# A change to a kernel

A Trainium2 kernel in raw Bass. Each change is traced through the code before it is run; then its result is given, and at the end why.

## The inputs

From the reference program:

~~~python
D_MODEL = 1024
BATCH = 1
SEQ = 512
DEPTH = 2
S5_WIDTH = D_MODEL // 2
S5_GROUP_CH = 16
S5_GROUPS = S5_WIDTH // S5_GROUP_CH
S5_STATE = 64
LRU_WIDTH = D_MODEL // 2
LRU_BLOCKS = 8
LRU_BLOCK_DIM = LRU_WIDTH // LRU_BLOCKS
CONV_WIDTH = 4
RG_C = 8.0
EVEN_IN = S5_WIDTH + 2 * LRU_WIDTH
EVEN_OUT = S5_WIDTH + LRU_WIDTH
MLA_HEADS = 8
Q_LORA = 384
KV_LORA = 256
NOPE_DIM = 128
ROPE_DIM = 64
V_DIM = 128
QK_DIM = NOPE_DIM + ROPE_DIM
MLA_IN = Q_LORA + KV_LORA + ROPE_DIM
ROPE_THETA = 10000.0
Q_BLOCK = 128
N_GROUPS = 8
EXPERTS_PER_GROUP = 8
N_EXPERTS = N_GROUPS * EXPERTS_PER_GROUP
TOP_K = 2
D_EXPERT = 256
MOE_BLOCK = 128
N_EVEN = (DEPTH + 1) // 2
N_ODD = DEPTH // 2
RMS_EPS = 1e-6
NEG_INF = -1e30
kernel_name = "hybrid_s5_rglru_mla_hmoe"
~~~

The reference program's inputs, by name, type and shape:

~~~text
x: float32 [1, 512, 1024]
positions: int32 [1, 512]
ev_norm: float32 [1, 1024]
ev_w_in: float32 [1, 1024, 1536]
s5_lambda_re: float32 [1, 32, 64]
s5_lambda_im: float32 [1, 32, 64]
s5_log_dt: float32 [1, 32]
s5_b_re: float32 [1, 32, 64, 16]
s5_b_im: float32 [1, 32, 64, 16]
s5_c_re: float32 [1, 32, 16, 64]
s5_c_im: float32 [1, 32, 16, 64]
s5_d: float32 [1, 32, 16]
s5_glu_w: float32 [1, 512, 512]
s5_glu_b: float32 [1, 512]
lru_conv_w: float32 [1, 4, 512]
lru_conv_b: float32 [1, 512]
lru_wa: float32 [1, 8, 64, 64]
lru_ba: float32 [1, 512]
lru_wi: float32 [1, 8, 64, 64]
lru_bi: float32 [1, 512]
lru_lambda: float32 [1, 512]
ev_w_out: float32 [1, 1024, 1024]
od_norm: float32 [1, 1024]
mla_w_in: float32 [1, 1024, 704]
mla_cq_norm: float32 [1, 384]
mla_ckv_norm: float32 [1, 256]
mla_w_uq: float32 [1, 384, 1536]
mla_w_ukv: float32 [1, 256, 2048]
mla_q_norm: float32 [1, 192]
mla_k_norm: float32 [1, 192]
mla_w_o: float32 [1, 1024, 1024]
ffn_norm: float32 [2, 1024]
moe_w_group: float32 [2, 1024, 8]
moe_b_group: float32 [2, 8]
moe_w_expert: float32 [2, 1024, 64]
moe_b_expert: float32 [2, 64]
moe_w1: float32 [2, 64, 1024, 256]
moe_w3: float32 [2, 64, 1024, 256]
moe_w2: float32 [2, 64, 256, 1024]
~~~

## The kernel

This version passes the check below. Parts that the changes do not touch are left out, as marked.

~~~python
import math
import concourse.bass as bass
from concourse import mybir
from contextlib import ExitStack
import numpy as np
F32 = mybir.dt.float32
I32 = mybir.dt.int32
ALU = mybir.AluOpType
ACT = mybir.ActivationFunctionType
AX = mybir.AxisListType
P = 128
D = 1024
T = 512
TC = T // P
KC = D // P
W5 = 512
MT = W5 // P
NS5 = 16
LC = 4
NC = T // LC
H = 8
QL, KVL, NOPE, ROPE, VD = 384, 256, 128, 64, 128
# ... lines 23 to 25 left out
NG, EG = 8, 8
NE = NG * EG
DE = 256
FC = DE // P
CAP = 64
QUART = CAP // 4
OVMAX = 2 * T // CAP - 1
NBLK = NE + OVMAX + 1
PAIR = 2 * CAP
NPAIR = NE // 2
EPS = 1e-6
ROUND = 12582912.0
TWO_PI = 2.0 * math.pi
PI_1 = 6.28125
# ... lines 40 to 45 stand in the diff
C_END = 1216
def shape_constants():
    c = np.zeros((P, C_END), np.float32)
    r = np.arange(P)
    c[:, C_ID:C_ID + P] = np.eye(P)
    c[:, C_UP:C_UP + P] = r[:, None] < r[None, :]
    c[:, C_ONE:C_ONE + P] = 1.0
    c[:, C_ID2:C_ID2 + CAP] = np.eye(CAP)[r % CAP]
    c[:, C_MASK:C_MASK + P] = np.where(r[None, :] <= r[:, None], 0.0, -1e30)
    c[:, C_T:C_T + T] = np.arange(T)
    c[:, C_E:C_E + NE] = np.arange(NE) * CAP
    c[:, C_I:C_I + 16] = np.arange(16)
# ... lines 58 to 64 stand in the diff
    with ctx:
        def sb(name, shape, dt=F32):
            return ctx.enter_context(nc.sbuf_tensor(name, shape, dt))
        def sem(name):
            return ctx.enter_context(nc.semaphore(name))
        ring = [sb(f"ring{b}", [P, 3, KC * DE]) for b in range(RING)]
        x = sb("x", [P, TC, D])
        rega = sb("region_a", [P, TC * D])
        regb = sb("region_b", [P, KC * T])
        wbuf = sb("wbuf", [P, 2 * KC * 512])
# ... lines 75 to 81 stand in the diff
        used = sb("used", [1, NE], I32)
        ps = ctx.enter_context(nc.psum_tensor("ps", [P, 8, 512], F32))
        ident = con[:, C_ID:C_ID + P]
        tri = con[:, C_UP:C_UP + P]
        ones = con[:, C_ONE:C_ONE + P]
        id2 = con[:, C_ID2:C_ID2 + CAP]
        mask = con[:, C_MASK:C_MASK + P]
        tcount = con[:, C_T:C_T + T]
        spot = [0]
# ... lines 91 to 97 stand in the diff
        ssq, root, rstd = small(4), small(4), small(4)
        h = rega[:, :].rearrange("p (c d) -> p c d", c=TC)
        hT = regb[:, :].rearrange("p (k t) -> p k t", k=KC)
        r2 = ring[2][:, :, :].rearrange("p a b -> p (a b)")
        r3 = ring[3][:, :, :].rearrange("p a b -> p (a b)")
        r1 = ring[1][:, :, :].rearrange("p a b -> p (a b)")
        hrow = [nc.dram_tensor(f"hrow{l}", [T, D], F32, kind="Internal").ap() for l in range(2)]
# ... lines 105 to 108 left out
        s_h = sem("s_h")
        s_tr = sem("s_tr")
        s_eva, s_evv = sem("s_eva"), sem("s_evv")
        s_eps = sem("s_eps")
        s_bar = sem("s_bar")
        s_v = sem("s_v")
# ... lines 115 to 120 left out
        def vlink(ins):
            chain["v"] += 1
            ins.then_inc(s_v, 1)
            nc.vector.wait_ge(s_v, chain["v"])
# ... lines 125 to 130 left out
            ins.then_inc(s_a, 1)
            nc.scalar.wait_ge(s_a, chain["a"])
        def barrier(eng, n):
# ... lines 134 to 144 stand in the diff
                S.activation(junk[n], x[:, c, :], ACT.Square, accum_out=ssq[:, c:c + 1]).then_inc(s_ssq, 1)
                S.wait_ge(s_ssq, TC * n + c + 1)
                S.activation(root[:, c:c + 1], ssq[:, c:c + 1], ACT.Sqrt, bias=eps, scale=1.0 / D)\
                    .then_inc(s_root, 1)
        def norm_scalar(n):
# ... lines 150 to 156 stand in the diff
            if c == 0:
# ... lines 158 to 175 stand in the diff
        HC = T * NS5 // LC // 2
        def by_group(v):
# ... lines 178 to 191 left out
        pa, pb = extra[:, 0:2048], extra[:, 2048:4096]
        pc, pd = rega[:, 0:2048], rega[:, 2048:4096]
# ... lines 194 to 196 left out
        xT = r3[:, 2048:2048 + MT * XW].rearrange("p (m t) -> p m t", m=MT)
        lruw = r3[:, 4108:4620].rearrange("p (a m n) -> p a m n", a=2, m=MT)
        xfT = [r3[:, m * T:(m + 1) * T] for m in range(MT)]
        rT = r1[:, 0:2048].rearrange("p (m t) -> p m t", m=MT)
        iT = r1[:, 2048:4096].rearrange("p (m t) -> p m t", m=MT)
# ... lines 202 to 208 stand in the diff
        pw = [small(16 * (LC + 1)).rearrange("p (s j) -> p s j", s=NS5) for _ in range(2)]
        dskip = small(16)
        eye32 = small(32)
        chp = small(MT * 10)
# ... lines 213 to 246 left out
        s_yb = sem("s_yb")
        s_op = sem("s_op")
# ... lines 249 to 255 stand in the diff
            TE.wait_ge(s_ev_x[0], 16)
            hs = hT.rearrange("p k (c i) -> p k i c", i=LC)
            for i in range(LC):
                for k in range(KC):
# ... lines 260 to 363 left out
            for n in range(8):
                if n >= 4:
                    TE.wait_ge(s_xr, n - 3)
# ... lines 367 to 370 left out
                last.then_inc(s_op, 1)
        def outproj_tensor(lhs):
            for n in range(8):
                if n < 2:
                    TE.wait_ge(s_wb[n], 32)
# ... lines 376 to 393 stand in the diff
        def even_scalar():
            S.wait_ge(s_prm, 1)
            S.activation(s5q[1], s5q[2], ACT.Exp).then_inc(s_pra, 1)
            S.activation(mag4, s5q[2], ACT.Exp, scale=float(LC)).then_inc(s_pra, 1)
# ... lines 398 to 419 left out
            for n in range(2 * MT):
                S.wait_ge(s_s5p, UTE + n + 1)
                S.activation(wb[n // MT][:, (n % MT) * T:(n % MT + 1) * T], ps[:, ((4, 0)[n // MT] + n % MT), :],
                             ACT.Copy).then_inc(s_s5e, 1)
# ... lines 424 to 435 left out
            for m in range(MT):
                S.wait_ge(s_conv, MT)
                S.activation(xT[:, m, 0:T], rT[:, m, :], ACT.Exp, scale=cl[:, m:m + 1]).then_inc(s_ab, 1)
# ... lines 439 to 455 left out
        def toep_out(q, bank):
            S.wait_ge(s_s5p, TT + q + 1)
            src = ps[:, bank, :].rearrange("p (s n) -> p s n", s=4)
# ... lines 459 to 462 left out
        def lru_out(m):
# ... lines 464 to 466 left out
            S.activation(xT[:, m, 3:3 + T], ps[:, 4 + m, :], ACT.Copy).then_inc(s_pje, 1)
        def tt(o, p, q, op):
            vlink(V.tensor_tensor(o, p, q, op))
        def ts(o, p, s1, op1, s2=None, op2=None):
            if s2 is None:
                vlink(V.tensor_scalar(o, p, s1, None, op1))
            else:
                vlink(V.tensor_scalar(o, p, s1, s2, op1, op2))
        def stt(o, p, s, q, op1, op2):
            vlink(V.scalar_tensor_tensor(o, p, s, q, op1, op2))
        rho_hi, rho_lo, mag4 = s5q[12], s5q[13], s5q[14]
        def even_vector_rates():
# ... lines 479 to 494 left out
            V.nop().then_inc(s_prm, 1)
# ... lines 496 to 502 left out
        def even_vector():
# ... lines 504 to 556 left out
            for dst, (p1, p2, op) in ((bd[0], (pwr, pwi, ALU.subtract)), (bd[1], (pwi, pwr, ALU.add))):
                for i in range(LC):
                    V.tensor_tensor(bt4[0][:, :, i, :], qr, up(p1, LC - 1 - i), ALU.mult)
                    ins = V.tensor_tensor(bt4[1][:, :, i, :], qi_, up(p2, LC - 1 - i), ALU.mult)
# ... lines 561 to 577 left out
            def conv(m):
# ... lines 579 to 582 left out
                for j in range(3):
                    ins = V.scalar_tensor_tensor(xfT[m], xT[:, m, j:j + T], convw[j][:, m:m + 1], xfT[m],
# ... lines 585 to 641 left out
        def even_gpsimd():
# ... lines 643 to 683 left out
            for i in range(LC):
                r = slice(32 * i, 32 * i + 32)
                ins = G.tensor_tensor(toep[r, :, 32 * i:32 * i + 32], toep[r, :, 32 * i:32 * i + 32], dg[r, :, :], ALU.add)
# ... lines 687 to 703 left out
        rows = [r1[:, 2560:6144], r3[:, 0:3584]]
# ... lines 705 to 760 left out
        def odd_tensor():
# ... lines 762 to 772 left out
            for u, (kind, c, n) in enumerate(UNITS):
# ... lines 774 to 790 left out
                else:
                    if n == 0:
                        TE.wait_ge(s_qn, c + 1)
                    for j in range(4):
                        if n < 2:
                            src = qi[c % 2][:, 4 * n + j, 0:NOPE]
                        elif n < 4:
                            src = ki[c % 2][:, 4 * (n - 2) + j, :]
                        else:
                            src = rp[c % 2][:, 8 * (n - 4) + 2 * j:8 * (n - 4) + 2 * j + 2, :]\
# ... lines 801 to 847 left out
        def odd_scalar():
# ... lines 849 to 868 left out
            for kind, c, n in UNITS:
# ... lines 870 to 892 left out
                src = bank.rearrange("p (h t) -> p h t", h=4)
# ... lines 894 to 896 left out
                elif n < 4:
                    S.activation(kTn[:, 4 * (n - 2):4 * (n - 2) + 4, cc], src, ACT.Copy, scale=gnk).then_inc(s_qa, 1)
                else:
                    S.activation((qTr, kTr)[n - 4][:, :, cc], src, ACT.Copy).then_inc(s_qa, 1)
            for n in range(H * TC + 2):
# ... lines 902 to 909 left out
                if m >= 0:
# ... lines 911 to 914 left out
                    S.activation(pT[m % 2][:, 0:nk], ps[:, 3 + m % 2, 0:nk], ACT.Copy).then_inc(s_pte, 1)
        def odd_vector():
# ... lines 917 to 925 left out
            V.nop().then_inc(s_ang, 1)
# ... lines 927 to 929 left out
            for c in range(TC):
# ... lines 931 to 935 left out
                V.nop().then_inc(s_cn, 1)
            for c in range(TC):
# ... lines 938 to 942 left out
                V.nop().then_inc(s_hs, 1)
                for n in range(4):
                    u = unit("kv", c, n)
                    V.wait_ge(s_q, u + 1)
                    src = ps[:, u % 8, :].rearrange("p (h d) -> p h d", h=2)
                    V.tensor_copy(k_[:, 2 * n:2 * n + 2, :], src[:, :, 0:NOPE])
                    V.tensor_copy(vbuf[:, c, 2 * n * VD:(2 * n + 2) * VD].rearrange("p (h d) -> p h d", h=2),
                                  src[:, :, NOPE:NOPE + VD]).then_inc(s_qv, 1)
                V.wait_ge(s_hsq, 3 * c + 2)
                vlink(V.reduce_sum(hss[:, 8:16], sq[:, 0:H * NOPE].rearrange("p (h d) -> p h d", h=H), AX.X))
                V.nop().then_inc(s_hs, 1)
                V.wait_ge(s_hsq, 3 * c + 3)
                ts(hss[:, 8:16], hss[:, 8:16], krss, ALU.add)
                V.nop().then_inc(s_hs, 1)
# ... lines 957 to 959 left out
                rk = hrs[:, 8:16][:, :, None]
# ... lines 961 to 976 left out
                V.nop().then_inc(s_qn, 1)
# ... lines 978 to 1000 left out
        s_ang0 = sem("s_ang0")
        rwb = sb("rwb", [P, KC, 72])
# ... lines 1003 to 1023 stand in the diff
        w13 += [v.rearrange("p (a n) -> p a n", a=2) for v in (wbuf[:, 0:4096], rega[:, :])]
        w2 = [ring[b][:, 2, :] for b in range(RING)] + [wbuf[:, 4096:6144], wbuf[:, 6144:8192]]
        SLOTS = len(w2) // 2
        TURNS = [len(range(b, NPAIR, SLOTS)) for b in range(SLOTS)]
        xin = [regb[:, i * 1024:(i + 1) * 1024] for i in range(2)]
        xtr = [regb[:, 2048 + i * 1024:2048 + (i + 1) * 1024].rearrange("p (k s) -> p k s", k=KC) for i in range(2)]
        hid = [extra[:, i * DE:(i + 1) * DE] for i in range(2)]
        hidT = [extra[:, 512 + i * FC * PAIR:512 + (i + 1) * FC * PAIR].rearrange("p (f s) -> p f s", f=FC)
                for i in range(2)]
# ... lines 1033 to 1039 stand in the diff
        s_gu = sem("s_gu")
        s_re = sem("s_re")
        s_rt = sem("s_rt")
        s_rc = sem("s_rc")
        s_hot, s_hp = sem("s_hot"), sem("s_hp")
        s_dst = sem("s_dst")
        s_ov = sem("s_ov")
        s_hst = sem("s_hst")
        ml = {n: [sem(f"{n}{l}") for l in range(2)] for n in (
            "s_xtp", "s_xte", "s_up", "s_si", "s_ac", "s_ht", "s_hte", "s_dn", "s_ye",
            "s_ga", "s_ow", "s_ox", "s_ostep", "s_oys")}
        s_xi = [[sem(f"s_xi{l}{j}") for j in range(2)] for l in range(2)]
        s_yst = [[sem(f"s_yst{l}{j}") for j in range(2)] for l in range(2)]
# ... lines 1053 to 1118 stand in the diff
            vlink(V.tensor_tensor_scan(ovs, ones[:, 0:NE], ovb, 0.0, ALU.mult, ALU.add))
# ... lines 1120 to 1156 stand in the diff
            vlink(V.reduce_sum(ovf[0:1, 0:16], ovw[:, :, :], AX.X))
            ts(ovf[0:1, 0:16], ovf[0:1, 0:16], float(NE - 1), ALU.min)
            ts(ovf[0:1, 16:17], ovs[0:1, NE - 1:NE], 0.5, ALU.mult, 0.25, ALU.add)
            ts(ovf[0:1, 16:17], ovf[0:1, 16:17], ROUND, ALU.add)
# ... lines 1161 to 1175 stand in the diff
                                     bounds_check=T - 1, oob_is_err=False).then_inc(s_xi[l][j], 16)
            for g in range(2):
                quarters(2 * p + g, g, rows)
        def ex_scatter(l, p, j):
            G.wait_ge(ml["s_ye"][l], 2 * p + 2)
            G.sem_inc(s_gate2, 1)
            glink_at(G.tensor_copy(icol[0:CAP, 4 + 2 * j:6 + 2 * j], blkidx[0:CAP, 1, bass.ds(2 * p, 2)]), s_ic[l][1], p + 1)
            def rows(g, n):
# ... lines 1184 to 1194 left out
        def glink_at(ins, s, n):
            ins.then_inc(s, 1)
            G.wait_ge(s, n)
            G.sem_inc(s_gate2, 1)
# ... lines 1199 to 1204 left out
        def te_xtrans(l, p, j, first):
            TE.wait_ge(s_xi[l][j], 16 * (p - j) + 32)
            if not first:
                TE.wait_ge(ml["s_xte"][l], 2 * p)
            TE.sem_inc(s_gate4, 1)
            for k in range(KC):
                last = TE.transpose(ps[:, k // 4, (k % 4) * PAIR:(k % 4 + 1) * PAIR], xin_block(j, k), ident)
            last.then_inc(ml["s_xtp"][l], 1)
# ... lines 1213 to 1257 left out
        def moe_scalar(l):
            def xt(p, j, first):
                S.wait_ge(ml["s_xtp"][l], p + 1)
# ... lines 1261 to 1269 left out
            def yout(p, j, first):
# ... lines 1271 to 1273 left out
                S.activation(yo[j][:, 512:1024], ps[:, 7, :], ACT.Copy).then_inc(ml["s_ye"][l], 1)
            xt(0, 0, True)
            def two(i, first, last):
                for j in range(2):
                    p = 2 * i + j
                    gate(p, j, first)
                    if not (last and j == 1):
                        xt(p + 1, (j + 1) % 2, first and j == 0)
                    yout(p, j, first)
            two(0, True, False)
            with S.Fori(1, NPAIR // 2 - 1) as i:
# ... lines 1285 to 1294 stand in the diff
                    if not last:
                        ex_gather(l, p + 2, j)
# ... lines 1297 to 1300 left out
        def moe_vector(l):
            def xt(p, j, first):
                V.wait_ge(ml["s_xtp"][l], p + 1)
# ... lines 1304 to 1334 left out
        def up_weights_load(b, w, e, s):
            for n, name in enumerate(("moe_w1", "moe_w3")):
                src = a[name][w][bass.ds(e, 1), :, :].rearrange("a (p k) f -> p (a k f)", k=KC)
                nc.sync.dma_start(w13[b][:, n, :], src).then_inc(s, 16)
        def down_weights_load(b, w, e, s):
            src = a["moe_w2"][w][bass.ds(e, 1), :, :].rearrange("a (p k) f -> p (a k f)", k=FC)
            nc.sync.dma_start(w2[b], src).then_inc(s, 16)
        def moe_sync(l):
            SP = nc.sync
            def one(p, slot):
                SP.wait_ge(ml["s_up"][l], p - SLOTS + 1)
                SP.sem_inc(s_gate, 1)
# ... lines 1347 to 1349 left out
                SP.sem_inc(s_gate, 1)
                for g in range(2):
                    down_weights_load(2 * slot + g, l, 2 * p + g, s_w2[slot])
            SP.wait_ge(s_op, 8 * (l + 1))
# ... lines 1354 to 1379 left out
        def extra_tensor(l):
            def body(i):
                TE.wait_ge(ml["s_ox"][l], 32 * (i + 1))
                TE.sem_inc(s_gate4, 1)
# ... lines 1384 to 1407 left out
        def extra_scalar(l):
            def body(i):
# ... lines 1410 to 1412 left out
                S.activation(yo[0][:, 512:1024], ps[:, 7, :], ACT.Copy).then_inc(ml["s_ostep"][l], 1)
# ... lines 1414 to 1428 left out
        def extra_gpsimd(l):
            def body(i):
                glink_at(G.tensor_copy(icol[0:CAP, 0:2], blkidx[0:CAP, 0, bass.ds(2 * i + NE, 2)]), s_oic[l], 2 * i + 1)
                for g in range(2):
                    G.indirect_dma_start(xin[0][CAP * g:CAP * (g + 1), :], None, hrow[l],
                                         bass.IndirectOffsetOnAxis(ap=icol[0:CAP, g:g + 1], axis=0),
                                         bounds_check=T - 1, oob_is_err=False).then_inc(ml["s_ox"][l], 16)
                G.wait_ge(ml["s_ostep"][l], STEPS * i + OYR)
                glink_at(G.tensor_copy(icol[0:CAP, 4:6], blkidx[0:CAP, 1, bass.ds(2 * i + NE, 2)]), s_oic[l], 2 * i + 2)
                for g in range(2):
                    G.indirect_dma_start(ytok[l], bass.IndirectOffsetOnAxis(ap=icol[0:CAP, 4 + g:5 + g], axis=0),
                                         yo[0][CAP * g:CAP * (g + 1), :], None, bounds_check=2 * T - 1,
                                         oob_is_err=False).then_inc(ml["s_oys"][l], 16)
                G.wait_ge(ml["s_oys"][l], 32 * (i + 1))
                G.sem_inc(s_gate2, 1)
            extra_blocks(G, l, body)
        s_gate2, s_gate4 = sem("s_gate2"), sem("s_gate4")
        s_ic = [[sem(f"s_ic{l}{j}") for j in range(2)] for l in range(2)]
        s_oic = [sem(f"s_oic{l}") for l in range(2)]
        def extra_sync(l):
# ... lines 1449 to 1452 left out
            with SP.If(0 < nov):
                with SP.Fori(0, OVPAIR) as i:
                    with SP.If(i < nov):
# ... lines 1456 to 1460 left out
                        SP.sem_inc(s_gate, 1)
        def combine_sync(l):
            for j in range(2):
                nc.sync.wait_ge(s_yst[l][j], 8 * NE)
# ... lines 1465 to 1471 left out
        def combine_vector(l):
            for n in range(8):
                c, k = n // 2, n % 2
                V.wait_ge(s_gat[n % 4], 16 * (2 * l + n // 4 + 1))
                ins = V.scalar_tensor_tensor(x[:, c, :], gath[:, n % 4, :], g12[:, 4 * k + c:4 * k + c + 1],
# ... lines 1477 to 1483 left out
        def _(sp):
            sp.dma_start(con[:, 0:P], a["p_const"][:, 0:P]).then_inc(s_id, 16)
            for c in range(TC):
                sp.dma_start(x[:, c, :], a["x"][c * P:(c + 1) * P, :]).then_inc(s_x[c], 16)
            wv = a["ev_w_in"].rearrange("(p k) n -> p k n", k=KC)
            sp.dma_start(wcol[0], wv[:, :, 0:512]).then_inc(s_ev_x[0], 16)
            sp.dma_start(con[:, P:C_END], a["p_const"][:, P:C_END]).then_inc(s_con, 16)
            sp.dma_start(wcol[1], wv[:, :, 512:1024]).then_inc(s_ev_x[1], 16)
            sp.wait_ge(s_s5p, LC)
            sp.dma_start(wcol[0], wv[:, :, 1024:1536]).then_inc(s_ev_x[2], 16)
            wo = a["ev_w_out"].rearrange("(k p) n -> p k n", p=P)
            sp.wait_ge(s_pj, 2 * MT)
            sp.dma_start(glu, a["p_glu_w"]).then_inc(s_gw, 16)
            sp.dma_start(wout0[1], wo[:, :, 512:1024]).then_inc(s_wb[1], 16)
            sp.wait_ge(s_st, 1)
            sp.dma_start(wout0[0], wo[:, :, 0:512]).then_inc(s_wb[0], 16)
            sp.wait_ge(s_cy, MT)
            sp.wait_ge(s_yb, MT)
# ... lines 1502 to 1504 left out
            sp.wait_ge(ml["s_dn"][0], NPAIR - 2)
            wv = a["mla_w_in"].rearrange("(p k) n -> p k n", k=KC)
            for n in range(2):
                sp.dma_start(win[n], wv[:, :, n * HW:(n + 1) * HW]).then_inc(s_win, 16)
            extra_sync(0)
            combine_sync(0)
            sp.wait_ge(s_ch, TC)
            sp.dma_start(wuq, a["mla_w_uq"].rearrange("(k p) n -> p k n", p=P)).then_inc(s_uq, 16)
            sp.wait_ge(s_c, TC)
            sp.dma_start(wukv, a["mla_w_ukv"].rearrange("(k p) n -> p k n", p=P)).then_inc(s_ukv, 16)
            sp.wait_ge(s_q, unit("kv", TC - 1, 3) + 1)
            wo = a["mla_w_o"].rearrange("(k p) n -> p k n", p=P)
            for n in range(2):
                sp.dma_start(wout[n], wo[:, :, n * 512:(n + 1) * 512]).then_inc(s_wb[n], 16)
# ... lines 1519 to 1525 stand in the diff
            moe_sync(1)
            extra_sync(1)
            combine_sync(1)
            sp.wait_ge(s_out, 16 * TC)
            for l in range(2):
                for j in range(2):
                    sp.wait_ge(s_yst[l][j], 8 * NE)
        @block.gpsimd
        def _(g):
            def row_gain(n):
                if n:
                    g.wait_ge(s_h, TC * n)
                g.dma_start(gain[:, :], a["p_norms"][n:n + 1, :].to_broadcast([P, D])).then_inc(s_gain, 16)
            def router(l):
                src = a["moe_w_group"][l].rearrange("(p k) n -> p k n", k=KC)
                g.dma_start(rwb[:, :, 0:8], src).then_inc(s_rw, 16)
                src = a["moe_w_expert"][l].rearrange("(p k) n -> p k n", k=KC)
                g.dma_start(rwb[:, :, 8:72], src).then_inc(s_rw, 16)
                g.dma_start(rbias[:, :], a["p_rbias"][l:l + 1, :].to_broadcast([P, 72])).then_inc(s_rw, 16)
# ... lines 1545 to 1548 left out
            g.dma_start(lruw, a["p_gate_w"]).then_inc(s_lw, 16)
            router(0)
# ... lines 1551 to 1557 stand in the diff
                    row_gain(2)
                    g.dma_start(posi[:, :], a["p_pos"]).then_inc(s_pos, 16)
# ... lines 1560 to 1562 left out
                        g.dma_start(d_, a[nm].to_broadcast([P, ROPE])).then_inc(s_pos2, 16)
                moe_gpsimd(l)
# ... lines 1565 to 1576 stand in the diff
            norm_sums(0)
            even_scalar_dt()
# ... lines 1579 to 1585 stand in the diff
                    act.wait_ge(s_h, TC * (2 * l + 1) + c + 1)
                    act.dma_start(hrow[l][c * P:(c + 1) * P, :], h[:, c, :]).then_inc(s_hst, 16)
                route_scalar(l)
                moe_scalar(l)
                for j in range(2):
                    act.wait_ge(s_yst[l][j], 8 * NE)
                extra_scalar(l)
                if l:
                    for c in range(TC):
                        act.wait_ge(ml["s_ga"][1], 2 * c + 2)
# ... lines 1596 to 1608 stand in the diff
            vlink(v.memset(halfpi, math.pi / 2))
            v.nop().then_inc(s_eps, 1)
# ... lines 1611 to 1622 stand in the diff
                    v.wait_ge(s_yst[l][j], 8 * NE)
                extra_vector(l)
                combine_vector(l)
# ... lines 1626 to 1654 stand in the diff
    g = {n: np.asarray(v) for n, v in inputs.items()}
    def states(v):
        v = v.reshape((NS5, 2, 64) + v.shape[2:])
        return np.moveaxis(v, 0, 2).reshape((P, NS5) + v.shape[3:])
# ... lines 1659 to 1661 left out
    arr = {
# ... lines 1663 to 1675 left out
        "p_bc": np.concatenate([states(v).reshape(P, -1) for v in (
            g["s5_b_re"][0], g["s5_b_im"][0], g["s5_c_re"][0].transpose(0, 2, 1), g["s5_c_im"][0].transpose(0, 2, 1))],
            axis=1),
        "p_dskip": np.tile(g["s5_d"][0].reshape(NS5, 32).T, (LC, 1)),
# ... lines 1680 to 1696 left out
~~~

## The check

Each version is built for the chip and then run in the instruction-level simulator with its race detector on. The run must end, and the outputs must be finite and agree with the reference within bounds. A version can fail by a data race, a semaphore race, a deadlock, NaN or inf, wrong values, a read of memory that it has not written, or a refusal by the build. The simulator fills memory that was never written with NaN and refuses most reads of bytes that still belong to an earlier tile.

## Change 1, to the kernel above

~~~diff
--- before.py
+++ after.py
@@ -40,6 +40,7 @@
 PI_2 = float(np.float32(np.round((TWO_PI - PI_1) * 2.0 ** 22) / 2.0 ** 22))
 PI_3 = TWO_PI - PI_1 - PI_2
 RING = 4
+NOROW = 8 * T
 C_ID, C_UP, C_ONE, C_ID2, C_MASK = 0, 128, 256, 384, 448
 C_T, C_E, C_I, C_DESC, C_INVF = 576, 1088, 1152, 1168, 1176
 C_ID8 = 1208
@@ -58,7 +59,7 @@
     c[:, C_DESC:C_DESC + 8] = 8 - np.arange(8)
     c[:, C_INVF:C_INVF + ROPE // 2] = np.float32(1.0) / np.power(
         np.float32(10000.0), np.arange(0, ROPE, 2, dtype=np.float32) / np.float32(ROPE), dtype=np.float32)
-    c[:, C_ID8:C_ID8 + 8] = r[:, None] + P * np.arange(8)[None, :] + 1
+    c[:, C_ID8:C_ID8 + 8] = r[:, None] + P * np.arange(8)[None, :] - NOROW
     return c
 def hybrid_decoder(nc, a, out):
     ctx = ExitStack()
@@ -75,7 +76,7 @@
         gain = sb("gain", [P, D])
         con = sb("con", [P, C_END])
         extra = sb("extra", [P, 4096])
-        smalls = sb("smalls", [P, 860])
+        smalls = sb("smalls", [P, 890])
         blkidx = sb("blkidx", [P, 2, NBLK], I32)
         icol = sb("icol", [P, 8], I32)
         ovi = sb("ovi", [P, 17], I32)
@@ -91,7 +92,7 @@
         def small(n):
             s = smalls[:, spot[0]:spot[0] + n]
             spot[0] += n
-            assert spot[0] <= 860
+            assert spot[0] <= 890
             return s
         eps = small(1)
         halfpi = small(1)
@@ -134,11 +135,13 @@
             eng.drain().then_inc(s_bar, 1)
             eng.wait_ge(s_bar, 4 * n)
         V, S, G, TE = nc.vector, nc.scalar, nc.gpsimd, nc.tensor
-        junk = [r3[:, 0:1024], extra[:, 0:1024], extra[:, 2560:3584], extra[:, 2560:3584]]
+        junk = [r3[:, 0:1024], extra[:, 2048:3072], extra[:, 2560:3584], extra[:, 2560:3584]]
         s_xr = sem("s_xr")
         s_x = [sem(f"s_x{c}") for c in range(TC)]
         xready = [lambda c: (s_x[c], 16), lambda c: (s_xr, 2 * c + 2),
                   lambda c: (ml["s_ga"][0], 2 * c + 2), lambda c: (s_xr, 8 + 2 * c + 2)]
+        def nbank(n, c):
+            return 2 * ((0, 1, 3, 2)[c] if n % 2 else c)
         def norm_sums(n):
             for c in range(TC):
                 S.wait_ge(*xready[n](c))
@@ -150,7 +153,7 @@
             for c in range(TC):
                 S.wait_ge(s_tr, TC * n + c + 1)
                 S.activation(hT[:, 0:4, c * P:(c + 1) * P],
-                             ps[:, 2 * c, :].rearrange("p (k t) -> p k t", k=4), ACT.Copy).then_inc(s_eva, 1)
+                             ps[:, nbank(n, c), :].rearrange("p (k t) -> p k t", k=4), ACT.Copy).then_inc(s_eva, 1)
         def norm_rows(n, c):
             V.wait_ge(s_root, TC * n + c + 1)
             vlink(V.reciprocal(rstd[:, c:c + 1], root[:, c:c + 1]))
@@ -158,18 +161,20 @@
                 V.wait_ge(s_gain, 16 * (n + 1))
             V.scalar_tensor_tensor(h[:, c, :], x[:, c, :], rstd[:, c:c + 1], gain[:, :],
                                    ALU.mult, ALU.mult).then_inc(s_h, 1)
-        def norm_vector(n):
-            for c in range(TC):
+        def norm_vector(n, rows):
+            for c in rows:
                 V.wait_ge(s_tr, TC * n + c + 1)
                 V.tensor_copy(hT[:, 4:8, c * P:(c + 1) * P],
-                              ps[:, 2 * c + 1, :].rearrange("p (k t) -> p k t", k=4)).then_inc(s_evv, 1)
+                              ps[:, nbank(n, c) + 1, :].rearrange("p (k t) -> p k t", k=4)).then_inc(s_evv, 1)
+        def norm_transposes(n, c):
+            TE.wait_ge(s_h, TC * n + c + 1)
+            hs = h[:, c, :].rearrange("p (q k) -> p k q", k=KC)
+            for k in range(KC):
+                last = TE.transpose(ps[:, nbank(n, c) + k // 4, (k % 4) * P:(k % 4 + 1) * P], hs[:, k, :], ident)
+            last.then_inc(s_tr, 1)
         def norm_tensor(n):
             for c in range(TC):
-                TE.wait_ge(s_h, TC * n + c + 1)
-                hs = h[:, c, :].rearrange("p (q k) -> p k q", k=KC)
-                for k in range(KC):
-                    last = TE.transpose(ps[:, 2 * c + k // 4, (k % 4) * P:(k % 4 + 1) * P], hs[:, k, :], ident)
-                last.then_inc(s_tr, 1)
+                norm_transposes(n, c)
             TE.wait_ge(s_eva, TC * (n + 1))
             TE.wait_ge(s_evv, TC * (n + 1))
         r0 = ring[0][:, :, :].rearrange("p a b -> p (a b)")
@@ -202,7 +207,7 @@
         gT = regb[:, 0:2048].rearrange("p (m t) -> p m t", m=MT)
         glu = regb[:, 2048:4096].rearrange("p (k n) -> p k n", k=MT)
         yg = pb.rearrange("p (m t) -> p m t", m=MT)
-        ya = pd.rearrange("p (m t) -> p m t", m=MT)
+        ya = pa.rearrange("p (m t) -> p m t", m=MT)
         s5p = small(16 * 3)
         lam_re, lam_im, ldt = s5p[:, 0:16], s5p[:, 16:32], s5p[:, 32:48]
         s5q = [small(16) for _ in range(15)]
@@ -249,7 +254,6 @@
         wout = [w.rearrange("p (k n) -> p k n", k=KC) for w in (wbuf[:, 0:4096], regb[:, :])]
         wcol = [wbuf[:, i * 4096:(i + 1) * 4096].rearrange("p (k n) -> p k n", k=KC) for i in range(2)]
         wout0 = [wcol[1], wcol[0]]
-        OB = [4, 0]
         U4E, UTE, WBE = 4, 8, 16
         XH, TT = 16, 18
         def even_tensor():
@@ -376,18 +380,19 @@
                 if n >= 4:
                     TE.wait_ge(s_xr, 8 + n - 3)
                 for k in range(KC):
-                    last = TE.matmul(ps[:, (n + 2) % 4, :], lhs(k, n // 2), wout[n % 2][:, k, :],
+                    last = TE.matmul(ps[:, 4 + (n + 2) % 4, :], lhs(k, n // 2), wout[n % 2][:, k, :],
                                      start=k == 0, stop=k == KC - 1)
                 last.then_inc(s_op, 1)
         def outproj_vector(layer):
             for n in range(8):
                 V.wait_ge(s_op, 8 * layer + n + 1)
                 xs = x[:, n // 2, (n % 2) * 512:(n % 2 + 1) * 512]
-                V.tensor_tensor(xs, ps[:, OB[layer] + (n + 2) % 4, :], xs, ALU.add).then_inc(s_xr, 1)
-                if n in (3, 5):
+                V.tensor_tensor(xs, ps[:, 4 + (n + 2) % 4, :], xs, ALU.add).then_inc(s_xr, 1)
+                if n in (2, 4, 6):
                     norm_rows(1 + 2 * layer, n // 2 - 1)
-            for c in (2, 3):
-                norm_rows(1 + 2 * layer, c)
+            norm_vector(1 + 2 * layer, [0])
+            norm_rows(1 + 2 * layer, 3)
+            norm_vector(1 + 2 * layer, [1, 2, 3])
         def even_scalar_dt():
             S.wait_ge(s_par, 16 * NPAR)
             S.activation(s5q[0], ldt, ACT.Exp).then_inc(s_pra, 1)
@@ -1003,21 +1008,22 @@
         rbias = sb("rbias", [P, 72])
         R = extra[:, 2048:3072]
         R2 = extra[:, 3072:4096]
-        lg = R[:, 0:288].rearrange("p (c n) -> p c n", c=TC)
-        m1 = R[:, 288:544].rearrange("p (c e) -> p c e", c=TC)
-        m2 = R[:, 544:800].rearrange("p (c e) -> p c e", c=TC)
+        t8e = R[:, 0:32].rearrange("p (c g) -> p c g", c=TC)
+        s8 = R[:, 32:64].rearrange("p (c g) -> p c g", c=TC)
+        j8 = R[:, 64:128].rearrange("p (j c e) -> p j c e", j=2, c=TC)
+        u8 = R[:, 128:160].rearrange("p (c e) -> p c e", c=TC)
         oh = R[:, 800:832].rearrange("p (c g) -> p c g", c=TC)
         t8 = R[:, 832:864].rearrange("p (c g) -> p c g", c=TC)
         eg = R[:, 864:896].rearrange("p (c g) -> p c g", c=TC)
         o1 = R[:, 896:928].rearrange("p (c g) -> p c g", c=TC)
         o2 = R[:, 928:960].rearrange("p (c g) -> p c g", c=TC)
         ovb, ovs = R2[:, 64:128], R2[:, 128:192]
-        m12 = R[:, 288:800].rearrange("p (j e) -> p j e", j=8)
-        dst = R2[:, 256:512].rearrange("p (c e) -> p c e", c=TC)
+        o12 = R[:, 896:960].rearrange("p (j c e) -> p j c e", j=2, c=TC)
         mm = R2[:, 512:768].rearrange("p (c e) -> p c e", c=TC)
         wk = R2[:, 768:1024].rearrange("p (c e) -> p c e", c=TC)
         gmx, v1, v2, pg, g12, tm = small(4), small(4), small(4), small(4), small(8), small(4)
-        destf, blkf, base8 = small(8), small(8), small(8)
+        destf, blkf, base8, ov8, tm12 = small(8), small(8), small(8), small(8), small(8)
+        tmg, gb, vd = small(4), small(4), small(4)
         ovf = small(17)
         ovw = extra[0:1, 1024:2048].rearrange("p (i e) -> p i e", i=16)
         w13 = [ring[b][:, 0:2, :] for b in range(RING)]
@@ -1033,7 +1039,6 @@
         yo = [extra[:, 1024 + i * D:1024 + (i + 1) * D] for i in range(2)]
         hot_s = extra[:, 0:8 * CAP].rearrange("p (j s) -> p j s", j=8)
         hot_b = extra[:, 512:512 + 8 * NBLK].rearrange("p (j b) -> p j b", j=8)
-        hot8 = extra[:, 0:8 * NE].rearrange("p (j e) -> p j e", j=8)
         gath = rega[:, :].rearrange("p (b d) -> p b d", b=4)
         s_rw = sem("s_rw")
         s_lg = sem("s_lg")
@@ -1053,66 +1058,78 @@
         s_w13 = [sem(f"s_w13{b}") for b in range(SLOTS)]
         s_w2 = [sem(f"s_w2{b}") for b in range(SLOTS)]
         def route_tensor(l):
+            n = 1 + 2 * l
+            norm_transposes(n, 0)
+            norm_transposes(n, 1)
+            norm_transposes(n, 2)
             TE.wait_ge(s_rw, 48 * l + 48)
-            for c in range(TC):
+            lg = ps[:, 0, 0:TC * 72].rearrange("p (c n) -> p c n", c=TC)
+            def logits(c):
+                TE.wait_ge(s_eva, TC * n + c + 1)
+                TE.wait_ge(s_evv, TC * n + c + 1)
+                if c == 0:
+                    TE.matmul(lg, ident, rbias[:, None, :].to_broadcast([P, TC, 72]), start=True, stop=False)
                 for k in range(KC):
-                    last = TE.matmul(ps[:, c, 0:72], hT[:, k, c * P:(c + 1) * P], rwb[:, k, :],
-                                     start=k == 0, stop=k == KC - 1)
-            last.then_inc(s_lg, 1)
+                    last = TE.matmul(lg[:, c, :], hT[:, k, c * P:(c + 1) * P], rwb[:, k, :],
+                                     start=False, stop=c == TC - 1 and k == KC - 1)
+                return last
+            logits(0)
+            logits(1)
+            norm_transposes(n, 3)
+            logits(2)
+            logits(3).then_inc(s_lg, 1)
             TE.wait_ge(s_rt, l + 1)
             rk = ps[:, 4, 0:(TC + 1) * NE]
-            TE.matmul(rk[:, 0:NE], tri, mm[:, 0, :], start=True, stop=True)
             for b in range(TC):
-                last = TE.matmul(rk[:, (b + 1) * NE:], ones, mm[:, b:b + 1, :].to_broadcast([P, TC - b, NE]),
-                                 start=b == 0, stop=b == TC - 1)
-                if b == TC - 2:
-                    TE.matmul(rk[:, NE:TC * NE], tri, mm[:, 1:TC, :], start=False, stop=False)
+                last = TE.matmul(rk[:, TC * NE:], ones, mm[:, b, :], start=b == 0, stop=b == TC - 1)
+            last.then_inc(s_rc, 1)
+            TE.matmul(rk[:, 0:TC * NE], tri, mm[:, :, :], start=True, stop=False)
+            for b in range(TC - 1):
+                last = TE.matmul(rk[:, (b + 1) * NE:TC * NE], ones, mm[:, b:b + 1, :].to_broadcast([P, TC - 1 - b, NE]),
+                                 start=False, stop=b == TC - 2)
             last.then_inc(s_rc, 1)
         def table_tensor(l):
-            TE.wait_ge(s_hot, l + 1)
             for j in range(8):
+                TE.wait_ge(s_hot, 8 * l + j + 1)
                 last = TE.matmul(ps[0:CAP, 6, 0:NBLK], hot_s[:, j, :], hot_b[:, j, :], start=j == 0, stop=j == 7)
             last.then_inc(s_hp, 1)
-        def first_max(oneh, val, best):
+        def first_max(oneh, val, best, order):
             vlink(V.reduce_max(best, val, AX.X))
             tt(t8, val, best[:, :, None].to_broadcast([P, TC, 8]), ALU.is_equal)
             tt(t8, t8, con[:, C_DESC:C_DESC + 8][:, None, :].to_broadcast([P, TC, 8]), ALU.mult)
-            vlink(V.reduce_max(tm, t8, AX.X))
-            tt(oneh, t8, tm[:, :, None].to_broadcast([P, TC, 8]), ALU.is_equal)
+            vlink(V.reduce_max(order, t8, AX.X))
+            tt(oneh, t8, order[:, :, None].to_broadcast([P, TC, 8]), ALU.is_equal)
+        def of_choice(out, src):
+            ohb = oh[:, :, :, None].to_broadcast([P, TC, NG, EG])
+            tt(wk[:, :, :].rearrange("p c (g e) -> p c g e", g=NG), src, ohb, ALU.mult)
+            vlink(V.reduce_sum(u8, wk[:, :, :].rearrange("p c (g e) -> p c e g", g=NG), AX.X))
+            tt(j8, o12, u8[:, None, :, :].to_broadcast([P, 2, TC, EG]), ALU.mult)
+            vlink(V.reduce_sum(out, j8.rearrange("p j c e -> p (j c) e"), AX.X))
         def route_vector(l):
+            lg = ps[:, 0, 0:TC * 72].rearrange("p (c n) -> p c n", c=TC)
             V.wait_ge(s_lg, l + 1)
-            tt(lg, ps[:, 0:4, 0:72], rbias[:, None, :].to_broadcast([P, TC, 72]), ALU.add)
             gl = lg[:, :, 0:8]
-            first_max(oh, gl, gmx)
-            tt(t8, gl, gmx[:, :, None].to_broadcast([P, TC, 8]), ALU.subtract)
-            V.nop().then_inc(s_gu, 1)
+            first_max(oh, gl, gmx, tmg)
             el = lg[:, :, 8:72].rearrange("p c (g e) -> p c g e", g=NG)
             w4 = wk[:, :, :].rearrange("p c (g e) -> p c g e", g=NG)
             tt(w4, el, oh[:, :, :, None].to_broadcast([P, TC, NG, EG]), ALU.mult)
             vlink(V.reduce_sum(eg, w4.rearrange("p c g e -> p c e g"), AX.X))
-            V.wait_ge(s_re, 2 * l + 1)
-            vlink(V.reduce_sum(pg, o2, AX.X))
-            vlink(V.reciprocal(pg, pg))
-            first_max(o1, eg, v1)
+            first_max(o1, eg, v1, tm12[:, 0:4])
             stt(eg, o1, -1e30, eg, ALU.mult, ALU.add)
-            first_max(o2, eg, v2)
-            tt(tm, v2, v1, ALU.subtract)
+            first_max(o2, eg, v2, tm12[:, 4:8])
+            tt(s8, o1, o2, ALU.add)
+            tt(mm[:, :, :].rearrange("p c (g e) -> p c g e", g=NG), oh[:, :, :, None].to_broadcast([P, TC, NG, EG]),
+               s8[:, :, None, :].to_broadcast([P, TC, NG, EG]), ALU.mult)
+            V.nop().then_inc(s_rt, 1)
+            tt(t8, gl, gmx[:, :, None].to_broadcast([P, TC, 8]), ALU.subtract)
+            tt(vd, v2, v1, ALU.subtract)
             V.nop().then_inc(s_gu, 1)
-            for m, o in ((m1, o1), (m2, o2)):
-                tt(m.rearrange("p c (g e) -> p c g e", g=NG), oh[:, :, :, None].to_broadcast([P, TC, NG, EG]),
-                   o[:, :, None, :].to_broadcast([P, TC, NG, EG]), ALU.mult)
-            tt(mm, m1, m2, ALU.add)
-            V.nop().then_inc(s_rt, 1)
-            V.wait_ge(s_re, 2 * l + 2)
-            ts(v2, v1, 1.0, ALU.add)
-            vlink(V.reciprocal(v2, v2))
-            tt(g12[:, 0:4], pg, v2, ALU.mult)
-            tt(g12[:, 4:8], g12[:, 0:4], v1, ALU.mult)
-            tt(hot8, m12, con[:, C_E:C_E + NE][:, None, :].to_broadcast([P, 8, NE]), ALU.mult)
-            vlink(V.reduce_sum(base8, hot8, AX.X))
-            V.wait_ge(s_rc, l + 1)
+            ts(gb, tmg, -512.0, ALU.mult, 4608.0, ALU.add)
+            stt(base8.rearrange("p (j c) -> p j c", j=2), tm12.rearrange("p (j c) -> p j c", j=2), -float(CAP),
+                gb[:, None, :].to_broadcast([P, 2, TC]), ALU.mult, ALU.add)
             rk = ps[:, 4, 0:TC * NE].rearrange("p (c e) -> p c e", c=TC)
             cnt = ps[:, 4, TC * NE:(TC + 1) * NE]
+            V.wait_ge(s_rc, 2 * l + 1)
             ts(ovb, cnt, 1.0 / CAP, ALU.mult, -(CAP + 1) / (2.0 * CAP), ALU.add)
             ts(ovb, ovb, ROUND, ALU.add)
             ts(ovb, ovb, -ROUND, ALU.add, 0.0, ALU.max)
@@ -1120,37 +1137,38 @@
             tt(ovb, ovs, ovb, ALU.subtract)
             ts(ovb, ovb, float(NE - 1), ALU.add, float(CAP), ALU.mult)
             tt(ovb, ovb, con[:, C_E:C_E + NE], ALU.subtract)
-            ts(wk, rk, float(CAP), ALU.is_ge)
-            tt(wk, wk, ovb[:, None, :].to_broadcast([P, TC, NE]), ALU.mult)
-            tt(dst, rk, wk, ALU.add)
-            m4 = m12.rearrange("p (j c) e -> p j c e", j=2)
-            tt(m4, m4, dst[:, None, :, :].to_broadcast([P, 2, TC, NE]), ALU.mult)
-            vlink(V.reduce_sum(destf, m12, AX.X))
+            of_choice(ov8, ovb.rearrange("p (g e) -> p g e", g=NG)[:, None, :, :].to_broadcast([P, TC, NG, EG]))
+            V.wait_ge(s_rc, 2 * l + 2)
+            of_choice(destf, rk.rearrange("p c (g e) -> p c g e", g=NG))
+            stt(ov8, destf, float(CAP), ov8, ALU.is_ge, ALU.mult)
             tt(destf, destf, base8, ALU.add)
+            tt(destf, destf, ov8, ALU.add)
             ts(blkf, destf, 1.0 / CAP, ALU.mult, -(CAP - 1) / (2.0 * CAP), ALU.add)
             ts(blkf, blkf, ROUND, ALU.add)
             ts(blkf, blkf, -ROUND, ALU.add)
             stt(destf, blkf, -float(CAP), destf, ALU.mult, ALU.add)
+            tt(hot_s, tcount[:, None, 0:CAP].to_broadcast([P, 8, CAP]),
+               destf[:, :, None].to_broadcast([P, 8, CAP]), ALU.is_equal)
             for j in range(8):
                 V.tensor_scalar(hot_b[:, j, :], tcount[:, 0:NBLK], blkf[:, j:j + 1],
-                                con[:, C_ID8 + j:C_ID8 + j + 1], ALU.is_equal, ALU.mult)
-            tt(hot_s, tcount[:, None, 0:CAP].to_broadcast([P, 8, CAP]),
-               destf[:, :, None].to_broadcast([P, 8, CAP]), ALU.is_equal)
-            V.nop().then_inc(s_hot, 1)
+                                con[:, C_ID8 + j:C_ID8 + j + 1], ALU.is_equal, ALU.mult).then_inc(s_hot, 1)
+            tg, tab = R[0:CAP, 128:128 + NBLK], ps[0:CAP, 6, 0:NBLK]
+            V.wait_ge(s_hp, l + 1)
+            ts(tg, tab, float(T - NOROW), ALU.is_ge, -float(T), ALU.mult)
+            V.scalar_tensor_tensor(blkidx[0:CAP, 0, :], tab, float(NOROW), tg, ALU.add, ALU.add).then_inc(s_dst, 1)
+            V.tensor_scalar(blkidx[0:CAP, 1, :], tab, float(NOROW), None, ALU.add)
             quarters_ = R2[0:1, 0:NE]
             ts(quarters_, cnt[0:1, :], float(QUART), ALU.is_gt)
             for j in range(2, CAP // QUART):
                 stt(quarters_, cnt[0:1, :], float(QUART * j), quarters_, ALU.is_gt, ALU.add)
-            V.tensor_copy(used[:, :], quarters_)
-            V.wait_ge(s_hp, l + 1)
-            tb, tg = R[0:CAP, 0:NBLK], R[0:CAP, 128:128 + NBLK]
-            ts(tg, ps[0:CAP, 6, 0:NBLK], 0.0, ALU.is_equal, 8.0 * T, ALU.mult)
-            stt(tb, ps[0:CAP, 6, 0:NBLK], -1.0, tg, ALU.add, ALU.add)
-            ts(tg, tb, float(T), ALU.is_ge, -float(T), ALU.mult)
-            tt(tg, tg, tb, ALU.add)
-            V.tensor_copy(blkidx[0:CAP, 0, :], tg)
-            vlink(V.tensor_copy(blkidx[0:CAP, 1, :], tb))
-            V.nop().then_inc(s_dst, 1)
+            V.tensor_copy(used[:, :], quarters_).then_inc(s_dst, 1)
+            V.wait_ge(s_re, 2 * l + 2)
+            vlink(V.reduce_sum(pg, t8e, AX.X))
+            vlink(V.reciprocal(pg, pg))
+            ts(v2, v1, 1.0, ALU.add)
+            vlink(V.reciprocal(v2, v2))
+            tt(g12[:, 0:4], pg, v2, ALU.mult)
+            tt(g12[:, 4:8], g12[:, 0:4], v1, ALU.mult)
             V.wait_ge(s_hst, 64 * l + 16 * TC)
             tt(ovw[:, :, :], ovs[0:1, None, :].to_broadcast([1, 16, NE]),
                con[0:1, C_I:C_I + 16][:, :, None].to_broadcast([1, 16, NE]), ALU.is_le)
@@ -1161,15 +1179,18 @@
             ts(ovf[0:1, 16:17], ovf[0:1, 16:17], -ROUND, ALU.add)
             V.tensor_copy(ovi[0:1, :], ovf[0:1, :]).then_inc(s_ov, 1)
         def route_scalar(l):
-            S.wait_ge(s_gu, 2 * l + 1)
-            S.activation(o2, t8, ACT.Exp).then_inc(s_re, 1)
-            S.wait_ge(s_gu, 2 * l + 2)
-            S.activation(v1, tm, ACT.Exp).then_inc(s_re, 1)
-        def ex_gather(l, p, j, first=False):
-            if not first:
-                G.wait_ge(ml["s_xtp"][l], p - 1)
-                G.sem_inc(s_gate2, 1)
-            glink_at(G.tensor_copy(icol[0:CAP, 2 * j:2 * j + 2], blkidx[0:CAP, 0, bass.ds(2 * p, 2)]), s_ic[l][0], p + 1)
+            S.wait_ge(s_gu, l + 1)
+            S.activation(t8e, t8, ACT.Exp).then_inc(s_re, 1)
+            S.activation(v1, vd, ACT.Exp).then_inc(s_re, 1)
+        def first_gather(l, p):
+            for g in range(2):
+                G.indirect_dma_start(xin[p][CAP * g:CAP * (g + 1), :], None, hrow[l],
+                                     bass.IndirectOffsetOnAxis(ap=blkidx[0:CAP, 0, 2 * p + g:2 * p + g + 1], axis=0),
+                                     bounds_check=T - 1, oob_is_err=False).then_inc(s_xi[l][p], 16)
+        def ex_gather(l, p, j):
+            G.wait_ge(ml["s_xtp"][l], p - 1)
+            G.sem_inc(s_gate2, 1)
+            glink_at(G.tensor_copy(icol[0:CAP, 2 * j:2 * j + 2], blkidx[0:CAP, 0, bass.ds(2 * p, 2)]), s_ic[l][0], p - 1)
             def rows(g, n):
                 G.indirect_dma_start(xin[j][CAP * g:CAP * g + n, :], None, hrow[l],
                                      bass.IndirectOffsetOnAxis(ap=icol[0:n, 2 * j + g:2 * j + g + 1], axis=0),
@@ -1285,10 +1306,11 @@
                 two(i, False, False)
             two(NPAIR // 2 - 1, False, True)
         def moe_gpsimd(l):
-            G.wait_ge(s_dst, l + 1)
             G.wait_ge(s_hst, 64 * l + 16 * TC)
-            ex_gather(l, 0, 0, True)
-            ex_gather(l, 1, 1, True)
+            G.wait_ge(s_dst, 2 * l + 1)
+            first_gather(l, 0)
+            first_gather(l, 1)
+            G.wait_ge(s_dst, 2 * l + 2)
             def two(i, last):
                 for j in range(2):
                     p = 2 * i + j
@@ -1519,7 +1541,7 @@
             sp.wait_ge(s_sc, H * TC)
             first_pair(1, 0)
             up_weights_load(2, 1, 2, s_w13[1])
-            sp.wait_ge(s_bar, 12)
+            sp.wait_ge(s_op, 16)
             up_weights_load(3, 1, 3, s_w13[1])
             for g in range(2):
                 down_weights_load(2 + g, 1, 2 + g, s_w2[1])
@@ -1551,7 +1573,6 @@
             even_gpsimd()
             g.wait_ge(s_s5p, TT + 4)
             row_gain(1)
-            barrier(g, 1)
             for l in range(2):
                 if l == 0:
                     g.wait_ge(s_h, 2 * TC)
@@ -1565,12 +1586,11 @@
                 for j in range(2):
                     g.wait_ge(s_yst[l][j], 8 * NE)
                 extra_gpsimd(l)
-                barrier(g, 2 + 2 * l)
+                barrier(g, 1 + l)
                 if l == 0:
                     router(1)
                     g.wait_ge(s_qn, TC)
                     row_gain(3)
-                    barrier(g, 3)
         @block.scalar
         def _(act):
             act.wait_ge(s_eps, 1)
@@ -1579,7 +1599,6 @@
             norm_scalar(0)
             even_scalar()
             norm_sums(1)
-            barrier(act, 1)
             for l in range(2):
                 norm_scalar(1 + 2 * l)
                 for c in range(TC):
@@ -1596,13 +1615,12 @@
                         act.dma_start(out[c * P:(c + 1) * P, :], x[:, c, :]).then_inc(s_out, 16)
                 else:
                     norm_sums(2)
-                barrier(act, 2 + 2 * l)
+                barrier(act, 1 + l)
                 if l == 0:
                     norm_scalar(2)
                     act.wait_ge(s_pos2, 80)
                     odd_scalar()
                     norm_sums(3)
-                    barrier(act, 3)
         @block.vector
         def _(v):
             v.memset(eps, EPS)
@@ -1611,12 +1629,10 @@
             for c in range(TC):
                 norm_rows(0, c)
             even_vector_rates()
-            norm_vector(0)
+            norm_vector(0, range(TC))
             v.wait_ge(s_con, 16)
             even_vector()
-            barrier(v, 1)
             for l in range(2):
-                norm_vector(1 + 2 * l)
                 route_vector(l)
                 moe_vector(l)
                 for j in range(2):
@@ -1626,29 +1642,25 @@
                 if l == 0:
                     for c in range(TC):
                         norm_rows(2, c)
-                barrier(v, 2 + 2 * l)
+                barrier(v, 1 + l)
                 if l == 0:
-                    norm_vector(2)
+                    norm_vector(2, range(TC))
                     v.wait_ge(s_pos2, 80)
                     odd_vector()
-                    barrier(v, 3)
         @block.tensor
         def _(t):
             t.wait_ge(s_id, 16)
             norm_tensor(0)
             even_tensor()
-            barrier(t, 1)
             for l in range(2):
-                norm_tensor(1 + 2 * l)
                 route_tensor(l)
                 table_tensor(l)
                 moe_tensor(l)
                 extra_tensor(l)
-                barrier(t, 2 + 2 * l)
+                barrier(t, 1 + l)
                 if l == 0:
                     norm_tensor(2)
                     odd_tensor()
-                    barrier(t, 3)
 def kernel(**inputs):
     import concourse.bacc as _bacc
     from concourse.bass_utils import run_bass_kernel_spmd as _run
~~~

### Trace

1. Hunks in order.
 - `NOROW = 8 * T` (4096); `C_ID8` holds id − 4096.
 - `smalls` goes 860 to 890.
 - `junk[1]` moves to `extra[2048:3072]`; `nbank` gives odd norms PSUM banks 0, 2, 6, 4; norm helpers split by row.
 - `ya` moves from `pd` (rega) to `pa` (extra 0:2048).
 - Layer 1 outproj moves from banks `(n+2)%4` to `4+(n+2)%4`; `norm_rows` runs at n = 2, 4, 6.
 - Router scratch (`t8e`, `s8`, `j8`, `u8`, `o12`) is re-laid in `R`; `hot8`, `m1`, `m2`, `dst` go.
 - `route_tensor`: transposes interleave with logits in bank 0, bias by matmul; ranks in bank 4 with two `s_rc` increments; `s_hot` 8 per layer.
 - `route_vector` reordered; two `s_dst` increments; `s_gu` one per layer.
 - `first_gather` reads `blkidx` directly; `s_ic` target becomes p − 1.
 - SP waits `s_op` 16 in place of `s_bar` 12; barriers 1 and 3 go, the others become `1 + l`.

2. Space and counts. New smalls are 8 + 8 + 4 + 4 + 4 = 28 columns, against a limit raised by 30. `s_bar`: four engines drain per barrier, so `4 * n` with n = 1, 2 gives 4 and 8. `s_ic`: the first `glink_at` on `s_ic[l][0]` is now p = 2 with target 1; p = 3 gives 2. `s_xi`: `first_gather` adds 2 × 16 = 32, and `te_xtrans` wants 32 for p = 0 and for p = 1 with j = 1. All agree.

3. Id arithmetic. An empty slot has tab = 0: `tg` = (0 ≥ 512 − 4096) × −512 = −512, so `blkidx[0]` = 3584, above bound 511, and `blkidx[1]` = 4096, above 1023. Id 5: tab = −4091, below −3584, so 5 and 5. Id 700: tab = −3396, so 700 − 512 = 188 and 700. `base8` = 4608 − 512(8 − g) − 64(8 − e) = 512g + 64e, the old value. `o12`, `tm12` and `ov8` all order (j c). Values are right.

4. `ya` and `junk[1]`. At n = 6 row 2 of `h` (rega 2048:3072) is written while outproj n = 7 may still read `ya`; the move to `pa` removes that overlap. Does `junk[1]` hit `yg` in `pb`? `S.wait_ge(*xready[1](c))` needs `s_xr` ≥ 2, so outproj n = 0 and 1 are complete, and the Trainium skill states that matmuls complete in program order, so earlier reads of `yg` on TensorE are over. Against `R`: V passes `V.wait_ge(s_root, ...)` for c = 3 before it writes `R`, and that follows the last Square. Other users of `pa` are in left-out lines.

5. Outproj against transposes. Outproj banks are 6, 7, 4, 5, 6, 7, 4, 5. Row 2 transposes into 6, 7 need `s_h` 4n+3, which V raises after the adds of n = 4, 5. Row 3 into 4, 5 needs `s_h` 4n+4, raised after the add of n = 7. Rows 0 and 1 use 0 to 3, outside outproj. Layer 1's attention use of banks 4 to 7 and its last evacuation wait are left out, so this stays unjudged.

6. Progress without the barriers. V at n = 2 waits for root of row 0; S gives it after `s_xr` 2, which V raised at n = 1. TE's third transpose waits for row 2, from n = 6. V's `norm_vector(..., [0])` waits for TE's first transposes, which need row 0 only. `norm_rows` 3 needs `s_xr` 8, raised at n = 7. No cycle. `hT` lies over outproj operands in regb; S and V write it only after `s_tr`, raised by a TE instruction after outproj.

7. Logits in bank 0. Row 0's transposes are there too; `logits(0)` waits `s_eva` and `s_evv` at 4n+1, so both evacuations of row 0 are finished. The bias matmul has `start=True` over 288 columns; the others have `start=False`. The row 3 transposes in between write banks 4 and 5, so bank 0's bits survive. V reads after `s_lg`, and TE's next writes are in bank 4. This closes.

8. Ranks in bank 4. `rk = ps[:, 4, 0:(TC + 1) * NE]` covers columns 0:320 of one 2 KiB bank. TE writes the counts to columns 256:320 in four matmuls and does `last.then_inc(s_rc, 1)`, value 1 at l = 0. With no wait, it goes on with `TE.matmul(rk[:, 0:TC * NE], tri, mm[:, :, :], start=True, stop=False)` and three more matmuls of 192, 128 and 64 columns into the same bank, then raises `s_rc` to 2.

9. What does V do between the two values? It does `V.wait_ge(s_rc, 2 * l + 1)` and then `ts(ovb, cnt, 1.0 / CAP, ...)`, where `cnt = ps[:, 4, TC * NE:(TC + 1) * NE]`. This is a VectorE read of bank 4 on all 128 partitions. `V.wait_ge(s_rc, 2 * l + 2)` comes only later, after the scan and `of_choice(ov8, ...)`. Nothing in TE's stream waits for V between the increments, so nothing orders the tri matmul with the read of `cnt`.

10. Do the disjoint columns save it? The start clears bits, not data, so the counts keep their bytes. But the Trainium skill's PSUM page says a TensorE write and a VectorE read on one bank and 32-partition quadrant at once raise PSUM_COLLISION, and that disjoint columns do not help; the rule is to guard by bank. All quadrants are shared here. Before the change V waited for the single `s_rc` increment after the last matmul. The new split makes the overlap in layer 0 already. This one does not close.

11. Remaining places. `s_hot`: `hot_s` is linked before the eight `hot_b` writes, and TE waits 8l + j + 1 per block. `hot_b` and `ovw` overlap at extra 1024:1152, but `ovw` follows `s_hp`. `first_gather` starts on `s_dst` 2l + 1 and reads only `blkidx[:, 0]`, while V writes `blkidx[:, 1]`. Could the MoE matmuls overwrite bank 4 or 6 before V's last reads there? V's own evacuations in `moe_vector` come after `route_vector`; the first transposes go only to banks 0 and 1, and the waits in front of the following writes are in left-out lines. The Exp writes `t8e` and `v1`, and V reads them after `s_re` 2l + 2, which is raised twice per layer.

12. SP's `s_op` 16: all layer 1 outproj matmuls are complete, so ring 3's use by the odd layer ahead of them is over as far as the printed lines show.

13. Weighing. Values, counts and progress hold. The fault met first is the bank 4 pair: TE rank matmuls against V's read of `cnt` after the first `s_rc`, unordered in both layers. The forecast is a PSUM bank conflict reported as a race. The doubt is whether the detector works per bank, since the bytes are disjoint; less weight goes to layer 1's unseen banks 4 to 7.

Verdict before the run: it fails with a data race (chance of passing: 36 in 100).

### Result

The version failed with a data race.

~~~text
PsumBankConflict: PSUM bank conflict (core 0): DVE READ(ps) and the earlier PE WRITE(ps) both use PSUM bank 4, partitions 0-31, and nothing orders them: the earlier instruction is PE instruction #697 and engine DVE is only synchronized with PE instructions through #693.
Prior Instruction I-5110 :  PE Matmult out=[dt.float32@ps_set+2240:[[4096, 128], [1, 64]]] in=[dt.float32@extra_set+3712:[[4096, 128], [1, 64]], dt.float32@con_set+256:[[1216, 128], [1, 128]]] start_tensor_calc=False stop_tensor_calc=True tile_size=(128, 128) tile_position=(0, 0)  update:S[s_rc]++1
Current Instruction I-3201 : DVE TensorScalarPtr wait:S[s_rc]>=1 out=[dt.float32@extra_set+3136:[[4096, 128], [1, 64]]] in=[dt.float32@ps_set+2304:[[4096, 128], [1, 64]], 0.015625, -0.5078125] op0=AluOpType.mult reverse0=False op1=AluOpType.add reverse1=False apply_transpose=False is_tensor_scalar_addr=False is_scalar_tensor_tensor=False is_tensor_tensor_scan=False negate_second_output=False  update:S[s_v]++1
~~~

## Trying a fix

Steps 8 to 10 found it. PE #693 is the last count matmul, carrying `s_rc` 1; #697, at 2240 (bank 4, column 192), is the last rank matmul. DVE reads `cnt` at 2304, column 256. The counts need their own bank; bank 5 keeps the early wait.

~~~diff
--- before.py
+++ after.py
@@ -1080,7 +1080,7 @@
             logits(3).then_inc(s_lg, 1)
             TE.wait_ge(s_rt, l + 1)
-            rk = ps[:, 4, 0:(TC + 1) * NE]
+            rk = ps[:, 4, 0:TC * NE]
             for b in range(TC):
-                last = TE.matmul(rk[:, TC * NE:], ones, mm[:, b, :], start=b == 0, stop=b == TC - 1)
+                last = TE.matmul(ps[:, 5, 0:NE], ones, mm[:, b, :], start=b == 0, stop=b == TC - 1)
             last.then_inc(s_rc, 1)
             TE.matmul(rk[:, 0:TC * NE], tri, mm[:, :, :], start=True, stop=False)
@@ -1129,5 +1129,5 @@
                 gb[:, None, :].to_broadcast([P, 2, TC]), ALU.mult, ALU.add)
             rk = ps[:, 4, 0:TC * NE].rearrange("p (c e) -> p c e", c=TC)
-            cnt = ps[:, 4, TC * NE:(TC + 1) * NE]
+            cnt = ps[:, 5, 0:NE]
             V.wait_ge(s_rc, 2 * l + 1)
             ts(ovb, cnt, 1.0 / CAP, ALU.mult, -(CAP + 1) / (2.0 * CAP), ALU.add)
~~~

After `s_rc` 1 TensorE writes only bank 4 while VectorE reads bank 5. Bank 5's last contents, row 3's transposes, are evacuated before `logits(3)` passes `s_evv`. The late `cnt` read for `quarters_` precedes `moe_vector`, on whose evacuations the next writes to bank 5 likely depend. No counts or space change. The main doubt is a hidden second fault, above all layer 1's outproj in banks 4 to 7. Chance of passing: 77 in 100.

The patched version passed the check.

The patch cures the fault, as far as the simulator shows; it was not run on a chip. It adds no wait and keeps the early read, at the price of one more bank. "TensorE writes only bank 4" holds for the first read of `cnt`; before the read for `quarters_`, TensorE also writes bank 6. What the forecast says of later writes to bank 5 rests on left-out lines. Moving `V.wait_ge(s_rc, 2 * l + 2)` ahead of the first read would also do, but gives up that overlap.

## Why change 1 failed

The deciding rule is on the Trainium skill's PSUM page: a TensorE write and a VectorE read in one bank and quadrant at once collide, disjoint columns included. Before the change counts and ranks already shared the bank, but V waited for the single `s_rc` increment after the last matmul. By that page a chip would be harmed if the accesses coincide: status 1004 and mostly wrong data for the reader.

The trace in hindsight. Steps 8 to 10 decided it, and they hold. The result settles step 13's doubt whether disjoint bytes would be caught: the checker reports by bank. Steps 4, 5, 11 and 12 leaned on left-out lines (the other users of `pa`, layer 1's use of banks 4 to 7, the waits before the MoE writes, ring 3's earlier use). The patched version keeps those lines and passes, so the simulator found nothing there; that proves nothing for a chip.

To carry over: when one completion semaphore is split so that VectorE or ScalarE can read a first PSUM result earlier, check which bank and quadrants the later matmuls write: accesses to columns apart in one bank and quadrant still collide if they coincide, so the early result needs another bank, other quadrants, the later wait, or a wait by TensorE for that read before the later matmuls.
